# A change to a kernel

A Trainium2 kernel in raw Bass. Each change is traced through the code before it is run; then its result is given, and at the end why.

## The inputs

From the reference program:

~~~python
D_MODEL = 1024
BATCH = 1
SEQ = 256
DEPTH = 2
HEAD_DIM = 64
SWA_Q_HEADS = 8
SWA_KV_HEADS = 2
SWA_G = SWA_Q_HEADS // SWA_KV_HEADS
DSA_Q_HEADS = 8
DSA_KV_HEADS = 1
DSA_G = DSA_Q_HEADS // DSA_KV_HEADS
IDX_HEADS = 8
IDX_DIM = 32
TOPK_MAX = 256
WINDOW = 128
BLOCK = 128
ROPE_THETA = 10000.0
PLE_DIM = 256
MIX_WIDTH = (SWA_Q_HEADS + DSA_Q_HEADS) * HEAD_DIM
D_FF = -(-(8 * D_MODEL) // (3 * 256)) * 256
DN_ALPHA = (2 * DEPTH) ** 0.25
DN_BETA = (8 * DEPTH) ** -0.25
LN_EPS = 1e-5
NEG = -1e30
IN_SIZES = (SWA_Q_HEADS * HEAD_DIM, SWA_KV_HEADS * HEAD_DIM, SWA_KV_HEADS * HEAD_DIM,
            DSA_Q_HEADS * HEAD_DIM, DSA_KV_HEADS * HEAD_DIM, DSA_KV_HEADS * HEAD_DIM,
            IDX_HEADS * IDX_DIM, IDX_DIM, IDX_HEADS)
IN_COLS = sum(IN_SIZES)
MEM_LEN = 256
MLA_HEADS = 8
MLA_NOPE = 64
MLA_ROPE = 32
MLA_V = 64
MLA_Q_RANK = 384
MLA_KV_RANK = 256
ROPE_BASE = 10000.0
NSA_HEADS = 8
NSA_KV_HEADS = 2
NSA_GROUP = NSA_HEADS // NSA_KV_HEADS
NSA_DH = 64
def setup_inputs(seed=0):
    out = dict(first_inputs(seed))
    for name, value in second_inputs(seed + 1).items():
        if name != "x":
            out[name + "_2"] = value
    return out
def setup_inputs(seed=0):
    import zlib
    import numpy as np
    out = dict(_drawn_inputs(seed))
    spreads = {}
    factors = {'attn_sinks': 8.0,
     'idx_k_g': 7.342,
     'idx_k_b': 8.0,
     'ln_in_g_2': 2.711,
     'ln_mem_g_2': 8.0,
     'ln_mem_b_2': 5.586,
     'mla_cq_g_2': 8.0,
     'mla_ckv_g_2': 8.0,
     'nsa_pe_k_2': 8.0,
     'nsa_w1_k_2': 3.11,
     'nsa_b1_k_2': 8.0,
     'nsa_w2_k_2': 3.294,
     'nsa_pe_v_2': 8.0,
     'nsa_b1_v_2': 8.0,
     'ffn_conv_b_2': 6.466}
    for name, (base, spread) in spreads.items():
        noise = np.random.default_rng([zlib.crc32(name.encode()), seed]).standard_normal(out[name].shape)
        drawn = base * np.exp(spread * noise) if base else spread * noise
        out[name] = __import__('jax').numpy.asarray(drawn.astype(out[name].dtype))
    for name, factor in factors.items():
        out[name] = (out[name] * factor).astype(out[name].dtype)
    return out
~~~

## The kernel

This version passes the check below. Parts that the changes do not touch are left out, as marked.

~~~python
from contextlib import ExitStack
import math
import numpy as np
import concourse.bass as bass
from concourse import mybir
F32 = mybir.dt.float32
F32R = mybir.dt.float32r
I32 = mybir.dt.int32
ALU = mybir.AluOpType
ACT = mybir.ActivationFunctionType
AX = mybir.AxisListType
P = 128
S = 256
NT = S // P
D = 1024
KD = D // P
L = 2
TC = 256
FF = 2816
FS = FF // TC
H = 8
DH = 64
# ... lines 23 to 31 left out
IN1_ORDER = (6, 5, 3, 4, 0, 1, 2)
CQ, CKV, KR, NQ, KC, KSL, VSL, KWN, VWN, GL, IN2 = 0, 384, 640, 672, 1184, 1440, 1568, 1696, 1824, 1952, 1976
QR, KVR = 384, 256
# ... lines 35 to 40 stand in the diff
def constants():
# ... lines 42 to 57 left out
    out = {
        "ident": np.eye(P), "causal": causal, "band": band, "alibi": alibi.reshape(P, H * S),
        "cmpbias": cmp.reshape(P, NT * H * (NC + 1)), "valid": valid,
# ... lines 61 to 66 stand in the diff
        return a.rearrange("(k p) n -> p k n", p=P)
    def ffn(block, l, gate, up, down):
# ... lines 69 to 74 left out
        for s in range(1, FS):
# ... lines 76 to 85 stand in the diff
            tiles.append(((1, "pg", l, k), rows(w["w_pg"][l])[:, :, k * TC:(k + 1) * TC]))
        gu = rows(w["w_gu"][l])
        ffn(1, l, gu[:, :, 0:FF], gu[:, :, FF:2 * FF], rows(w["w_down"][l]))
    for l in range(L):
        for k in range(8):
            tiles.append(((2, "in", l, k), rows(w["w_in_2"][l])[:, :, k * TC:min((k + 1) * TC, IN2)]))
        for k in range(2):
            tiles.append(((2, "uq", l, k), rows(w["mla_w_uq_2"][l])[:, :, k * 384:(k + 1) * 384]))
# ... lines 94 to 101 stand in the diff
        ffn(2, l, up[:, :, FF:2 * FF], up[:, :, 0:FF], rows(w["ffn_w_down_2"][l]))
    return tiles, {key: c for c, (key, _) in enumerate(tiles)}
# ... lines 104 to 116 left out
def build(nc, w, c, out):
# ... lines 118 to 123 stand in the diff
        def sb(name, shape, dt=F32):
            return ctx.enter_context(nc.sbuf_tensor(name, [P] + shape, dt))
        def sem(name):
            return ctx.enter_context(nc.semaphore(name))
        with nc.sbuf_tensor("raw", [P, NL, 2048], F32) as raw:
            pass
        wlo = sb("wlo", [NL, 2048], F32R)
        whi = sb("whi", [NW, 2048], F32R)
        xtok = sb("xtok", [NT, D])
        sy = sb("sy", [2, 2048])
        xhi = sb("xhi", [KD, S], F32R)
        xlo = sb("xlo", [KD, S], F32R)
        gb = sb("gb", [2, D])
        r1 = sb("r1", [4096])
        r2 = sb("r2", [4608])
# ... lines 139 to 144 stand in the diff
        band = sb("band", [S])
# ... lines 146 to 167 left out
        memhi = sb("memhi", [KD, S], F32R)
        memlo = sb("memlo", [KD, S], F32R)
# ... lines 170 to 187 left out
        psw = ctx.enter_context(nc.psum_tensor("psw", [P, 4, 512], F32))
        psa = ctx.enter_context(nc.psum_tensor("psa", [P, 4, 512], F32))
# ... lines 190 to 192 left out
        tile_done = sem("tile_done")
# ... lines 194 to 199 left out
        gb_loaded = sem("gb_loaded")
# ... lines 201 to 210 left out
        x_ready = sem("x_ready")
        act_turned = sem("act_turned")
        act_hi = sem("act_hi")
        act_ready = sem("act_ready")
# ... lines 215 to 236 left out
        o_ready = sem("o_ready")
# ... lines 238 to 243 left out
        mem_loaded = sem("mem_loaded")
# ... lines 245 to 268 left out
        cmp_turned = sem("cmp_turned")
# ... lines 270 to 276 stand in the diff
        xexp_done = sem("xexp_done")
# ... lines 278 to 282 left out
        prow = r3[:, 0:5 * P].rearrange("p (j c) -> p j c", j=5)
# ... lines 284 to 290 stand in the diff
        proj1 = r1[:, 0:NT * IN1].rearrange("p (t c) -> p t c", t=NT)
        roped = r2[:, 0:NT * 13 * P].rearrange("p (t c) -> p t c", t=NT)
        omix = r2[:, 0:NT * D].rearrange("p (t c) -> p t c", t=NT)
        headT = r3[:, 0:13 * S].rearrange("p (b s) -> p b s", b=13)
# ... lines 295 to 301 stand in the diff
        proj2 = r1[:, 0:NT * IN2].rearrange("p (t c) -> p t c", t=NT)
        qm = r2[:, 0:NT * H * MD].rearrange("p (t c) -> p t c", t=NT)
# ... lines 304 to 320 left out
        xkT = r1[:, 0:2048].rearrange("p (k s) -> p k s", k=KD)
        xvt = r1[:, 2048:4096].rearrange("p (t d) -> p t d", t=NT)
# ... lines 323 to 329 left out
        def tile_view(buf, n, i):
            ap = tiles[i][1]
            kt, cols = ap.shape[1], ap.shape[2]
            return buf[:, i % n, 0:kt * cols].rearrange("p (k c) -> p k c", k=kt)
# ... lines 334 to 336 left out
        def bank2(ps, b):
# ... lines 338 to 374 stand in the diff
        last_tiles = []
        for l in range(L):
# ... lines 377 to 385 stand in the diff
        const_dmas = [(causal[:], c["causal"]), (band[:], c["band"])]
        for l in range(L):
# ... lines 388 to 414 left out
        block = ctx.enter_context(nc.Block())
        @block.sync
        def _(sp):
            for t in range(NT):
                sp.dma_start(xtok[:, t, :], w["x"][0, t * P:(t + 1) * P, :]).then_inc(x_loaded, 16)
# ... lines 420 to 450 stand in the diff
                    for dst, src in angle_dmas:
                        sp.dma_start(dst, src).then_inc(angles_loaded, 16)
                if i >= 2:
                    for dst, src, loaded in small[0:8]:
# ... lines 455 to 460 stand in the diff
                i = ti[key]
                if i in pool_tiles:
                    pe.wait_ge(lo_pool, sum(1 for x in pool_tiles if x <= i))
                else:
                    pe.wait_ge(lo_ready, i + 1 - sum(1 for x in pool_tiles if x <= i))
                return tile_view(whi, NW, ti[key]), tile_view(wlo, NL, ti[key])
            def product(o, lh, ll, rh, rl, first, last):
                pe.matmul(o, lh, rh, start=first, stop=False)
                pe.matmul(o, lh, rl, start=False, stop=False)
                return pe.matmul(o, ll, rh, start=False, stop=last)
            def by_tokens(key, outs, ah, al, ready=None):
                wh, wl = take(key)
                kt = wh.shape[1]
                for t in range(NT):
                    for k in range(kt):
                        if ready is not None and t == 0 and k % 2 == 0:
                            pe.wait_ge(act_ready, 4 * turn[ready] + k // 2 + 1)
                        tok = slice(t * P, (t + 1) * P)
                        ins = product(outs[t], ah[:, k, tok], al[:, k, tok], wh[:, k, :], wl[:, k, :],
                                      k == 0, k == kt - 1)
                    if key in part and t == 0:
                        ins.then_inc(part_done, 1)
                ins.then_inc(tile_done, 1)
            def by_features(key, bank, ah, al, ready=None):
                wh, wl = take(key)
                kt = wh.shape[1]
                for ch in range(TC // P):
                    for k in range(kt):
                        if ready is not None and ch == 0 and k % 2 == 0:
                            pe.wait_ge(act_ready, 4 * turn[ready] + k // 2 + 1)
                        cols = slice(ch * P, (ch + 1) * P)
                        ins = product(bank[:, ch, :], wh[:, k, cols], wl[:, k, cols], ah[:, k, :], al[:, k, :],
                                      k == 0, k == kt - 1)
                ins.then_inc(tile_done, 1)
# ... lines 495 to 502 left out
            def norm_turns(key, ps, src=xtok):
                pe.wait_ge(x_ready, NT * (norms[key]["n"] + 1))
                turns(src, ps)
            def p_turns(l, bank):
                pe.wait_ge(p_loaded, 16 * (l + 1))
                for kk in range(2):
                    for t in range(NT):
# ... lines 510 to 515 stand in the diff
                for i in range(first, first + count + 2):
                    if i < first + count:
                        u, hf = divmod(i, 2)
                        kind, t = units[u][2:]
# ... lines 520 to 523 left out
                        for b in range(2):
                            for a in range(2):
                                h = a * 4 + hf * 2 + b
# ... lines 527 to 544 stand in the diff
                    if first <= i - 1 < first + count:
                        n = i - 1
                        u, hf = divmod(n, 2)
                        kind, t = units[u][2:]
# ... lines 549 to 587 left out
            for l in range(L):
                pe.wait_ge(p_ready, l + 1)
                wh, wl = take((1, "pp", l, 0))
                for k4 in range(4):
# ... lines 592 to 597 left out
                    ins.then_inc(pp_part if k4 < 3 else tile_done, 1)
                x_in = (1, "in", 0) if l == 0 else (1, "2", l - 1)
                norm_turns(x_in, psa)
                for q, k in enumerate(IN1_ORDER):
# ... lines 602 to 605 left out
                    cols = min(TC, IN1 - k * TC)
# ... lines 607 to 613 stand in the diff
# ... lines 614 to 658 left out
                for k in range(4):
                    bank = bank2(psw, k)
# ... lines 661 to 668 left out
            for l in range(L):
                x_in = (2, "in", 0) if l == 0 else (2, "3", l - 1)
                for k in range(8):
                    if k >= 4:
                        pe.wait_ge(proj2_ready, 8 * l + k - 3)
                    cols = min(TC, IN2 - k * TC)
# ... lines 675 to 685 stand in the diff
# ... lines 686 to 789 left out
                pe.wait_ge(o_ready, unit0(2, l) + 6)
                turns(omix, psw)
# ... lines 792 to 814 stand in the diff
                            ins = pe.matmul(psw[:, 2 * t + h // 2, (h % 2) * S:(h % 2 + 1) * S],
                                            xqT[:, 2 * h + kk, t * P:(t + 1) * P], xkT[:, 2 * h + kk, :],
# ... lines 817 to 842 left out
        def _(act):
            nxt = [0]
            def split(i):
                act.wait_ge(tile_loaded[i % NL], 16 * (i // NL + 1))
                if i >= NW:
                    act.wait_ge(tile_done, i - NW + 1)
                nc.scalar.activation(tile_flat(whi, NW, i), tile_flat(raw, NL, i), ACT.Copy).then_inc(hi_ready, 1)
            def serve(key):
                while nxt[0] <= min(ti[key] + NW, n_tiles - 1):
                    split(nxt[0])
                    nxt[0] += 1
            def turned_hi(key, ps, hi=xhi):
                for b in range(4):
                    act.wait_ge(act_turned, 4 * turn[key] + b + 1)
                    nc.scalar.activation(hi[:, 2 * b:2 * b + 2, :], bank2(ps, b), ACT.Copy).then_inc(act_hi, 1)
# ... lines 858 to 863 stand in the diff
                for i in range(first, first + count + 1):
                    if i < first + count:
                        u, hf = divmod(i, 2)
                        kind, t = units[u][2:]
# ... lines 868 to 873 left out
                        for b in range(2):
                            for a in range(2):
                                h = a * 4 + hf * 2 + b
                                ins = nc.scalar.activation(soft[:, u % 2, h, 0:nk], soft[:, u % 2, h, 0:nk], ACT.Exp,
# ... lines 878 to 883 stand in the diff
                            act.wait_ge(pt_done, m + 1)
                            if m >= 4:
# ... lines 886 to 891 stand in the diff
            split(2)
            nxt[0] = 3
            for l in range(L):
                for k4 in range(4):
                    if k4 < 3:
                        act.wait_ge(pp_part, 3 * l + k4 + 1)
                    else:
                        act.wait_ge(tile_done, ti[(1, "pp", l, 0)] + 1)
                    nc.scalar.activation(ple[:, :, k4 * TC:(k4 + 1) * TC], bank2(psw, k4),
                                         ACT.Copy).then_inc(pp_ready, 1)
# ... lines 902 to 906 left out
                for q, k in enumerate(IN1_ORDER):
                    cols = min(TC, IN1 - k * TC)
                    act.wait_ge(tile_done, ti[(1, "in", l, k)] + 1)
# ... lines 910 to 915 stand in the diff
                        nc.scalar.activation(pcol[:, j, 0:n], psa[:, 2 + j // 4, (j % 4) * P:(j % 4) * P + n], ACT.Copy)
# ... lines 917 to 941 left out
                for s in range(FS + 1):
                    f = FS * l + s
                    if s < FS:
# ... lines 945 to 947 left out
                        act.wait_ge(tile_done, ti[(1, "g", l, s)] + 1)
# ... lines 949 to 951 left out
                    if s == FS and l + 1 < L:
                        p_high(l + 1, 2 * ((l + 1) * FS % 2))
                    if s >= 1:
                        serve((1, "d", l, s - 1))
            for l in range(L):
                turned_hi((2, "in", 0) if l == 0 else (2, "3", l - 1), psw)
                for k in range(8):
                    cols = min(TC, IN2 - k * TC)
                    act.wait_ge(tile_done, ti[(2, "in", l, k)] + 1)
# ... lines 961 to 968 stand in the diff
# ... lines 969 to 975 left out
                for j in range(2):
                    act.wait_ge(tile_done, ti[(2, "uq", l, j)] + 1)
# ... lines 978 to 1005 left out
                for b in range(4):
                    act.wait_ge(mla_turned, 8 * l + b + 5)
                    nc.scalar.activation(mkT[0:MD, 2 * b:2 * b + 2, :], bank2(psa, b)[0:MD], ACT.Copy).then_inc(mla_ready, 1)
# ... lines 1009 to 1012 left out
                nc.scalar.activation(pcT, psa[:, 0, :].rearrange("p (j q) -> p j q", j=4), ACT.Copy).then_inc(cmp_pT, 1)
                attention(2, l)
# ... lines 1015 to 1033 stand in the diff
                    serve((2, "xq", l, k))
# ... lines 1035 to 1073 left out
        def _(dve):
# ... lines 1075 to 1080 left out
            def serve(key):
                while nxt[0] <= min(ti[key] + NW, n_tiles - 1):
                    if nxt[0] not in pool_tiles:
                        split(nxt[0])
                    nxt[0] += 1
            def norm(key, x, chunks, before=lambda t: None):
                nm = norms[key]
                for t in range(NT):
                    before(t)
                    dve.drain()
# ... lines 1091 to 1098 stand in the diff
                    dve.drain()
                    v.scalar_tensor_tensor(out=x[:, t, :], in0=x[:, t, :], scalar=rstd[:, t:t + 1],
                                           in1=nm["place"][:, 1, :], op0=ALU.mult, op1=ALU.add).then_inc(x_ready, 1)
            def half_stats(x, t):
                for half in range(2):
                    v.bn_stats(stats[:, t, half, :], x[:, t, half * 512:(half + 1) * 512])
            def turned_lo(key, ps, hi=xhi, lo=xlo):
                for b in range(4):
                    dve.wait_ge(act_hi, 4 * turn[key] + b + 1)
                    ks = slice(2 * b, 2 * b + 2)
                    v.tensor_tensor(lo[:, ks, :], bank2(ps, b), hi[:, ks, :].bitcast(F32),
                                    ALU.subtract).then_inc(act_ready, 1)
# ... lines 1111 to 1155 left out
            def residual_norm(keys, norm_key):
                def piece(k, ts, ps):
# ... lines 1158 to 1163 left out
                for k in range(3):
                    dve.wait_ge(tile_done, ti[keys[k]] + 1)
# ... lines 1166 to 1172 stand in the diff
                    piece(3, slice(t, t + 1), residual_banks(keys[3])[t].unsqueeze(1))
                norm(norm_key, xtok, 4, last)
            def ffn_norm(block, l, norm_key, join):
                key = (block, "d", l, FS - 1)
                def last(t):
                    if t == 0:
                        dve.wait_ge(part_done, part[key])
                    else:
                        dve.wait_ge(tile_done, ti[key] + 1)
# ... lines 1182 to 1234 left out
            for l in range(L):
# ... lines 1236 to 1241 left out
                for q, k in enumerate(IN1_ORDER):
# ... lines 1243 to 1267 left out
                    if q == 2:
                        for t in range(NT):
# ... lines 1270 to 1272 left out
                            rope(x, cos32[:, t, :], sin32[:, t, :], a, b, [
                                (roped[:, t, 10 * P:12 * P].rearrange("p (h d) -> p h d", h=8), lambda z: z[:, 0:8, :]),
# ... lines 1275 to 1280 stand in the diff
                            x = proj1[:, t, QB:QB + 576].rearrange("p (h d) -> p h d", h=9)
                            a = t1[:, 0:576].rearrange("p (h d) -> p h d", h=9)
                            b = t2[:, 0:576].rearrange("p (h d) -> p h d", h=9)
                            rope(x, cos64[:, t, :], sin64[:, t, :], a, b, [
                                (roped[:, t, 5 * P:9 * P].rearrange("p (r a d) -> p a r d", a=2, d=DH),
                                 lambda z: z[:, 0:8, :].rearrange("p (a r) d -> p a r d", a=2)),
                                (roped[:, t, 9 * P:10 * P].rearrange("p (h d) -> p h d", h=2),
                                 lambda z: z[:, 8:9, :].broadcast_to([P, 2, DH]))]).then_inc(qkb_roped, 1)
# ... lines 1289 to 1318 left out
                def finish(u, kind, t):
# ... lines 1320 to 1322 left out
                    v.reciprocal(rden[:, u % 2, :], den[:, u % 2, :])
# ... lines 1324 to 1330 stand in the diff
                turned_lo((1, "mix", l), psw)
# ... lines 1332 to 1375 left out
            for l in range(L):
                turned_lo((2, "in", 0) if l == 0 else (2, "3", l - 1), psw)
                for k in range(8):
                    serve((2, "in", l, k))
                    if k == 2:
# ... lines 1381 to 1401 left out
# ... lines 1402 to 1412 stand in the diff
                    v.tensor_copy(cT_hi[:, ks, :], ctmp[:, ks, :])
# ... lines 1414 to 1497 left out
                def finish2(u, kind, t):
# ... lines 1499 to 1505 stand in the diff
                        return
# ... lines 1507 to 1510 left out
                    v.tensor_tensor(omix[:, t, 512:1024], omix[:, t, 512:1024], otmp[:], ALU.add).then_inc(o_ready, 1)
# ... lines 1512 to 1523 stand in the diff
                    dve.wait_ge(xs_done, NT * l + t + 1)
# ... lines 1525 to 1574 left out
        def _(pool):
            g = nc.gpsimd
            def norm_scale(key):
                for t in range(NT):
# ... lines 1579 to 1586 stand in the diff
                                        tile_flat(whi, NW, i).bitcast(F32), ALU.subtract).then_inc(lo_pool, 1)
# ... lines 1588 to 1590 left out
            pool.wait_ge(tables_ready, 1)
# ... lines 1592 to 1597 stand in the diff
                t2 = pt[:, 2:4, :].rearrange("p a b -> p (a b)")[:, 384:1024].rearrange("p (h d) -> p h d", h=10)
                for t in range(NT):
# ... lines 1600 to 1606 left out
                                    t2[:, 0:8, :].rearrange("p (a r) d -> p a r d", a=2), ALU.add)
# ... lines 1608 to 1613 stand in the diff
                if l == L - 1:
                    norm_scale((2, "in", 0))
                low_parts(ti[(1, "d", l, FS - 1)])
# ... lines 1617 to 1624 stand in the diff
# ... lines 1625 to 1627 left out
                for e in range(2):
# ... lines 1629 to 1635 stand in the diff
                low_parts(ti[(2, "d", l, FS - 1)])
# ... lines 1637 to 1660 left out
~~~

## The check

Each version is built for the chip and then run in the instruction-level simulator with its race detector on. The run must end, and the outputs must be finite and agree with the reference within bounds. A version can fail by a data race, a semaphore race, a deadlock, NaN or inf, wrong values, a read of memory that it has not written, or a refusal by the build. The simulator fills memory that was never written with NaN and refuses most reads of bytes that still belong to an earlier tile.

## Change 1, to the kernel above

~~~diff
--- before.py
+++ after.py
@@ -35,6 +35,8 @@
 NC = 15
 MD = 96
 KVW = 160
+SLOTS1 = (0, 1, 2, 3, 4, 5, 6, 7)
+SLOTS2 = (0, 1, 2, 4, 6, 7, 8, 10)
 NL = 5
 NW = 3
 SWA, DSA, SLC, WIN, MLA = "swa", "dsa", "slc", "win", "mla"
@@ -61,6 +63,8 @@
         "inv": np.broadcast_to(inv, (P, 32)), "mcos": np.cos(ang), "msin": np.sin(ang),
     }
     return {k: np.ascontiguousarray(v, dtype=np.float32) for k, v in out.items()}
+def during_attention(block, l):
+    return [(block - 1, 4 * l + k) for k in range(4)]
 def plan_tiles(w):
     tiles = []
     def rows(a):
@@ -76,10 +80,14 @@
             gu(s)
             d(s - 1)
         d(FS - 1)
+    def memory_tiles(block, l):
+        for lm, k in during_attention(block, l):
+            tiles.append(((2, "kv", lm, k), rows(w["xa_wkv_2"][lm])[:, :, k * TC:(k + 1) * TC]))
     for l in range(L):
         tiles.append(((1, "pp", l, 0), rows(w["w_pp"][l])))
         for k in IN1_ORDER:
             tiles.append(((1, "in", l, k), rows(w["w_in"][l])[:, :, k * TC:min((k + 1) * TC, IN1)]))
+        memory_tiles(1, l)
         for k in range(4):
             tiles.append(((1, "o", l, k), rows(w["w_o"][l])[:, :, k * TC:(k + 1) * TC]))
         for k in range(4):
@@ -94,8 +102,8 @@
         tiles.append(((2, "ukv", l, 0), rows(w["mla_w_ukv_2"][l])))
         tiles.append(((2, "w1", l, 0), rows(w["nsa_w1_k_2"][l])))
         tiles.append(((2, "w1", l, 1), rows(w["nsa_w1_v_2"][l])))
-        for name, key, n in (("out", "w_out_2", 4), ("kv", "xa_wkv_2", 8), ("xq", "xa_wq_2", 4),
-                             ("xo", "xa_wo_2", 4)):
+        memory_tiles(2, l)
+        for name, key, n in (("out", "w_out_2", 4), ("xq", "xa_wq_2", 4), ("xo", "xa_wo_2", 4)):
             for k in range(n):
                 tiles.append(((2, name, l, k), rows(w[key][l])[:, :, k * TC:(k + 1) * TC]))
         up = rows(w["ffn_w_up_2"][l])
@@ -118,6 +126,11 @@
     tiles, ti = plan_tiles(w)
     units, chunk0 = plan_units()
     n_tiles = len(tiles)
+    slots = {1: SLOTS1, 2: SLOTS2}
+    def memory_slot(block, l, step):
+        if step not in slots[block]:
+            return None
+        return 16 * (block - 1) + 8 * l + slots[block].index(step)
     def unit0(block, l):
         return next(u for u, x in enumerate(units) if x[0] == block and x[1] == l)
     with ExitStack() as ctx:
@@ -139,6 +152,7 @@
         r3 = sb("r3", [4096])
         rt = sb("rt", [2048])
         pt = sb("pt", [4, 512])
+        plo = sb("plo", [512], F32R)
         rr = sb("rr", [2560], F32R)
         ident = sb("ident", [P])
         causal = sb("causal", [S])
@@ -270,7 +284,10 @@
         cmp_pT = sem("cmp_pT")
         cmp_pv = sem("cmp_pv")
         cmp_o = sem("cmp_o")
-        kv_ready = sem("kv_ready")
+        kv_part = sem("kv_part")
+        kv_staged = sem("kv_staged")
+        kv_stored = sem("kv_stored")
+        kv_loaded = sem("kv_loaded")
         xq_ready = sem("xq_ready")
         xs_done = sem("xs_done")
         xmax_done = sem("xmax_done")
@@ -284,7 +301,7 @@
         angs = r3[:, 1024:1024 + 6 * NT * 32].rearrange("p (j c) -> p j c", j=6)
         iscore = r3[:, 13 * S:13 * S + NT * S].rearrange("p (t k) -> p t k", t=NT)
         dmask = r2[:, NT * 13 * P:NT * 13 * P + NT * S].rearrange("p (t k) -> p t k", t=NT)
-        memory = r2[:, 0:NT * D].rearrange("p (t d) -> p t d", t=NT)
+        memory = sy[:, 1, :].rearrange("p (t d) -> p t d", t=NT)
         gb2 = r3[:, 0:2 * D].rearrange("p (i d) -> p i d", i=2)
         gbm = r3[:, 2 * D:4 * D].rearrange("p (i d) -> p i d", i=2)
         soft = sy[:].rearrange("p b (h k) -> p b h k", h=H)
@@ -295,7 +312,9 @@
         relu = sy[:, 1, :].rearrange("p (h k) -> p h k", h=H)
         ple = rt[:].rearrange("p (t d) -> p t d", t=NT)
         ptok = pt[:, 0, :].rearrange("p (t d) -> p t d", t=NT)
-        pT_hi, pT_lo = memhi[:, 0:2, :], memlo[:, 0:2, :]
+        pT_hi = rr[:, 2048:2560].rearrange("p (k s) -> p k s", k=2)
+        pT_lo = plo[:].rearrange("p (k s) -> p k s", k=2)
+        stage = [r1[:, 3584:4096].rearrange("p (b c) -> p b c", b=2), gb[:, 1, 512:1024].rearrange("p (b c) -> p b c", b=2)]
         hidh = rr[:, 0:1024].rearrange("p (b c s) -> p b c s", b=2, c=2)
         hidl = rr[:, 1024:2048].rearrange("p (b c s) -> p b c s", b=2, c=2)
         alibi = rt[:].rearrange("p (h k) -> p h k", h=H)
@@ -338,37 +357,36 @@
             return ps[:, b, :].rearrange("p (t c) -> p t c", t=2)
         def residual_banks(key):
             k = key[3]
-            split_tile = k == 3 and key in part
-            return [bank2(psw, k)[:, 0, :], bank2(psa, 0)[:, 1, :] if split_tile else bank2(psw, k)[:, 1, :]]
+            return [bank2(psw, k)[:, 0, :], bank2(psa, 0)[:, 1, :] if k == 3 else bank2(psw, k)[:, 1, :]]
         def bc(ap, n):
             return ap.unsqueeze(1).broadcast_to([P, n, ap.shape[1]])
         def bci(ap, n):
             return ap.unsqueeze(2).broadcast_to([P, ap.shape[1], n])
         norms = {}
         def add_norm(key, g, b, place=gb):
-            norms[key] = dict(n=len(norms), g=g, b=b, place=place)
+            norms[key] = dict(n=len(norms), g=g, b=b, place=place, loads=sum("g" in x for x in norms.values()) + 1)
         add_norm((1, "in", 0), w["ln_in_g"], w["ln_in_b"])
+        norms[(2, "mem", 0)] = dict(n=1, place=gbm)
         for l in range(L):
             add_norm((1, "1", l), w["ln1_g"][l], w["ln1_b"][l])
             add_norm((1, "2", l), w["ln2_g"][l], w["ln2_b"][l])
         add_norm((2, "in", 0), w["ln_in_g_2"], w["ln_in_b_2"], gb2)
-        add_norm((2, "mem", 0), w["ln_mem_g_2"], w["ln_mem_b_2"], gbm)
         for l in range(L):
             add_norm((2, "1", l), w["ln1_g_2"][l], w["ln1_b_2"][l])
             add_norm((2, "2", l), w["ln2_g_2"][l], w["ln2_b_2"][l])
             add_norm((2, "3", l), w["ln3_g_2"][l], w["ln3_b_2"][l])
-        gb_before = {0: [(1, "in", 0)]}
+        gb_before = {0: (1, "in", 0)}
         for l in range(L):
-            gb_before[ti[(1, "in", l, IN1_ORDER[6])]] = [(1, "1", l)]
-            gb_before[ti[(1, "g", l, 2)]] = [(1, "2", l)]
-            gb_before[ti[(2, "kv", l, 1)]] = [(2, "1", l)]
-            gb_before[ti[(2, "xo", l, 0)]] = [(2, "2", l)]
-            gb_before[ti[(2, "g", l, 3)]] = [(2, "3", l)]
-        gb_before[ti[(1, "g", 1, 4)]] = [(2, "in", 0), (2, "mem", 0)]
-        turn_keys = [(1, "in", 0)]
+            gb_before[ti[(1, "in", l, IN1_ORDER[6])]] = (1, "1", l)
+            gb_before[ti[(1, "g", l, 2)]] = (1, "2", l)
+            gb_before[ti[(2, "xq", l, 1)]] = (2, "1", l)
+            gb_before[ti[(2, "xo", l, 0)]] = (2, "2", l)
+            gb_before[ti[(2, "g", l, 3)]] = (2, "3", l)
+        gb_before[ti[(1, "g", 1, 4)]] = (2, "in", 0)
+        turn_keys = [(1, "in", 0), (2, "mem", 0)]
         for l in range(L):
             turn_keys += [(1, "mix", l), (1, "1", l)] + ([(1, "2", l)] if l + 1 < L else [])
-        turn_keys += [(2, "in", 0), (2, "mem", 0)]
+        turn_keys += [(2, "in", 0)]
         for l in range(L):
             turn_keys += [(2, "mix", l), (2, "1", l), (2, "xa", l), (2, "2", l)] + ([(2, "3", l)] if l + 1 < L else [])
         turn = {key: e for e, key in enumerate(turn_keys)}
@@ -377,9 +395,11 @@
             last_tiles += [(1, "o", l, 3), (1, "d", l, FS - 1)]
         for l in range(L):
             last_tiles += [(2, "out", l, 3), (2, "xo", l, 3), (2, "d", l, FS - 1)]
-        part = {key: q + 1 for q, key in enumerate(x for x in last_tiles if x[1] != "out")}
-        pool_tiles = [1, 2] + [ti[key] + q for key in last_tiles if key[1] != "out" for q in (2, 3)]
-        pool_tiles = [i for i in pool_tiles if i < n_tiles]
+        part = {key: q + 1 for q, key in enumerate(last_tiles)}
+        pool_tiles = [1, 2] + [ti[key] + q for key in last_tiles for q in (2, 3)]
+        pool_tiles += [ti[(2, "kv", l, k)] + NW for l in range(L) for k in range(8)]
+        pool_tiles = sorted(i for i in pool_tiles if i < n_tiles)
+        kv_halves = nc.dram_tensor("kv_halves", (L * 8 * 2, P, TC), F32, kind="Internal").ap()
         angle_dmas = [(inv[:], c["inv"])]
         angle_dmas += [(pos_i[:, t:t + 1], w["positions"][0, t * P:(t + 1) * P].rearrange("(p o) -> p o", o=1))
                        for t in range(NT)]
@@ -420,31 +440,41 @@
             sp.dma_start(ident[:], c["ident"]).then_inc(ident_loaded, 16)
             def load_gb(key):
                 x = norms[key]
-                if x["place"] is not gb:
+                if x["place"] is gb2:
                     sp.wait_ge(x_ready, NT * (norms[(1, "1", 1)]["n"] + 1))
-                elif x["n"]:
+                elif x["place"] is gb and x["n"]:
                     sp.wait_ge(x_ready, NT * x["n"])
                 sp.dma_start(x["place"][:, 0, :], x["g"].partition_broadcast(P)).then_inc(gb_loaded, 16)
                 sp.dma_start(x["place"][:, 1, :], x["b"].partition_broadcast(P)).then_inc(gb_loaded, 16)
             small = [(dst, src, consts_loaded) for dst, src in const_dmas]
             small += [(dst, src, params_loaded) for dst, src in param_dmas]
             for i in range(n_tiles):
-                for norm_key in gb_before.get(i, []):
-                    if tiles[i][0][1] == "kv":
-                        sp.wait_ge(o_ready, unit0(2, tiles[i][0][2]) + 6)
-                    load_gb(norm_key)
+                key = tiles[i][0]
+                if key[1] == "xq" and key[3] == 1:
+                    l = key[2]
+                    sp.wait_ge(o_ready, unit0(2, l) + 6)
+                    sp.wait_ge(kv_stored, 16 * 8 * (L + l + 1))
+                    load_gb(gb_before[i])
+                    mine = kv_halves[16 * l:16 * (l + 1)]
+                    sp.dma_start(xkT, mine[0:8].rearrange("n p s -> p n s")).then_inc(kv_loaded, 16)
+                    for t in range(NT):
+                        sp.dma_start(xvt[:, t, :].rearrange("p (k c) -> p k c", k=4),
+                                     mine[8 + t:16:2].rearrange("k p c -> p k c")).then_inc(kv_loaded, 16)
+                elif i in gb_before:
+                    load_gb(gb_before[i])
                 if i >= NL:
                     sp.wait_ge(tile_done, i - NL + 1)
-                key = tiles[i][0]
                 if key == (1, "d", 1, FS - 1):
                     sp.wait_ge(hid_ready, FS + 5)
                     sp.dma_start(rt[:], c["alibi"]).then_inc(alibi_loaded, 16)
-                if key == (1, "g", 1, 5):
+                if i == 2:
                     for t in range(NT):
                         sp.dma_start(memory[:, t, :], w["mem_2"][0, t * P:(t + 1) * P, :]).then_inc(mem_loaded, 16)
+                    for j, vec in enumerate((w["ln_mem_g_2"], w["ln_mem_b_2"])):
+                        sp.dma_start(gbm[:, j, :], vec.partition_broadcast(P)).then_inc(mem_loaded, 16)
                 if key[1] == "pp":
                     if key[2] >= 1:
-                        sp.wait_ge(x_ready, NT * 2 * key[2])
+                        sp.wait_ge(x_ready, NT * (norms[(1, "1", key[2] - 1)]["n"] + 1))
                     sp.dma_start(ptok, w["p"][key[2], 0].rearrange("(t p) d -> p t d", p=P)).then_inc(p_loaded, 16)
                 sp.dma_start(tile_view(raw, NL, i), tiles[i][1]).then_inc(tile_loaded[i % NL], 16)
                 if i == 0:
@@ -455,6 +485,7 @@
                         sp.dma_start(dst, src).then_inc(loaded, 16)
                     small = small[8:]
             sp.wait_ge(stored, 16 * NT)
+            sp.wait_ge(kv_stored, 16 * 16 * L)
         @block.tensor
         def _(pe):
             def take(key):
@@ -510,6 +541,23 @@
                         ins = pe.transpose(psw[:, bank, kk * S + t * P:kk * S + (t + 1) * P],
                                            ptok[:, t, kk * P:(kk + 1) * P], ident[:])
                 ins.then_inc(p_turned, 1)
+            def memory_half(n):
+                key, half = (2, "kv", n // 16, n // 2 % 8), n % 2
+                if half == 0:
+                    wh, wl = take(key)
+                else:
+                    wh, wl = tile_view(whi, NW, ti[key]), tile_view(wlo, NL, ti[key])
+                if n:
+                    pe.wait_ge(kv_staged, n)
+                piece = slice(half * P, (half + 1) * P)
+                for k in range(KD):
+                    if key[3] < 4:
+                        ins = product(psa[:, 3, 0:TC], wh[:, k, piece], wl[:, k, piece], memhi[:, k, :],
+                                      memlo[:, k, :], k == 0, k == KD - 1)
+                    else:
+                        ins = product(psa[:, 3, 0:TC], memhi[:, k, piece], memlo[:, k, piece], wh[:, k, :],
+                                      wl[:, k, :], k == 0, k == KD - 1)
+                ins.then_inc(tile_done if half else kv_part, 1)
             def attention(block, l, qT, kT, v, ready=lambda kind, t: None):
                 first = 2 * unit0(block, l)
                 count = 2 * sum(1 for x in units if x[0] == block and x[1] == l)
@@ -527,18 +575,21 @@
                                 ins = pe.matmul(psw[:, 2 * (i % 2) + a, b * S:b * S + nk],
                                                 qT(kind, h, t), kT(kind, h, nk), start=True, stop=True)
                         ins.then_inc(scores_done, 1)
+                    n = memory_slot(block, l, i - first)
+                    if n is not None:
+                        memory_half(n)
                     if i - 2 >= first:
                         n = i - 2
                         u, hf = divmod(n, 2)
                         kind, t = units[u][2:]
                         pe.wait_ge(pt_ready, chunk0[n + 1])
-                        if hf == 0 and u >= 2:
-                            pe.wait_ge(o_ready, u - 1)
+                        if hf == 0 and u >= 1:
+                            pe.wait_ge(o_ready, u)
                         blk = [(b, a, kb) for b in range(2) for a in range(2) for kb in range(t + 1)]
                         for q, (b, a, kb) in enumerate(blk):
                             h = a * 4 + hf * 2 + b
                             m = chunk0[n] + q // 4
-                            ins = pe.matmul(psa[:, 2 + u % 2, h * DH:(h + 1) * DH],
+                            ins = pe.matmul(psa[:, 2, h * DH:(h + 1) * DH],
                                             pt[:, m % 4, (q % 4) * P:(q % 4 + 1) * P], v(kind, h, kb),
                                             start=(kb == 0), stop=(kb == t))
                         ins.then_inc(pv_done, 1)
@@ -607,7 +658,10 @@
                     bank = bank2(psw, q % 4)
                     by_tokens((1, "in", l, k), [bank[:, t, 0:cols] for t in range(NT)], xhi, xlo,
                               x_in if q == 0 else None)
+                    if l == 0 and q == 5:
+                        norm_turns((2, "mem", 0), psa, memory)
                 if l == 0:
+                    pe.wait_ge(act_ready, 4 * (turn[(2, "mem", 0)] + 1))
                     pe.wait_ge(params_loaded, 16 * n_param_dmas)
                     for j, n in enumerate(param_rows):
                         ins = pe.transpose(psa[:, 2 + j // 4, (j % 4) * P:(j % 4) * P + n], prow[0:n, j, :],
@@ -675,11 +729,7 @@
                     bank = bank2(psw, k % 4)
                     by_tokens((2, "in", l, k), [bank[:, t, 0:cols] for t in range(NT)], xhi, xlo,
                               x_in if k == 0 else None)
-                    if l == 0 and k == 5:
-                        norm_turns((2, "mem", 0), psa, memory)
                 pe.wait_ge(c_normed, l + 1)
-                if l == 0:
-                    pe.wait_ge(act_ready, 4 * (turn[(2, "mem", 0)] + 1))
                 for b in range(3):
                     for kk in range(2 if b < 2 else 1):
                         for t in range(NT):
@@ -792,23 +842,11 @@
                 for k in range(4):
                     by_tokens((2, "out", l, k), residual_banks((2, "out", l, k)), xhi, xlo,
                               (2, "mix", l) if k == 0 else None)
-                def memory_product(k):
-                    if k >= 4:
-                        pe.wait_ge(kv_ready, 8 * l + k - 3)
-                    bank = bank2(psa, k % 4)
-                    if k < 4:
-                        by_features((2, "kv", l, k), bank, memhi, memlo)
-                    else:
-                        by_tokens((2, "kv", l, k), [bank[:, t, :] for t in range(NT)], memhi, memlo)
-                for k in range(2):
-                    memory_product(k)
-                norm_turns((2, "1", l), psw)
-                for k in range(2, 8):
-                    memory_product(k)
+                norm_turns((2, "1", l), psa)
                 for k in range(4):
                     by_features((2, "xq", l, k), bank2(psw, k), xhi, xlo, (2, "1", l) if k == 0 else None)
                 pe.wait_ge(xq_ready, 4 * (l + 1))
-                pe.wait_ge(kv_ready, 8 * (l + 1))
+                pe.wait_ge(kv_loaded, 48 * (l + 1))
                 for t in range(NT):
                     for h in range(4):
                         for kk in range(2):
@@ -858,6 +896,16 @@
             def p_high(l, bank):
                 act.wait_ge(p_turned, l + 1)
                 nc.scalar.activation(pT_hi, bank2(psw, bank), ACT.Copy).then_inc(p_hi, 1)
+            def memory_store(n, place):
+                if n % 2:
+                    act.wait_ge(tile_done, ti[(2, "kv", n // 16, n // 2 % 8)] + 1)
+                else:
+                    act.wait_ge(kv_part, n // 2 + 1)
+                if n >= 2:
+                    act.wait_ge(kv_stored, 16 * (n - 1))
+                nc.scalar.activation(place, psa[:, 3, 0:TC], ACT.Copy).then_inc(kv_staged, 1)
+                act.wait_ge(kv_staged, n + 1)
+                act.dma_start(kv_halves[n], place).then_inc(kv_stored, 16)
             def attention(block, l):
                 first = 2 * unit0(block, l)
                 count = 2 * sum(1 for x in units if x[0] == block and x[1] == l)
@@ -878,6 +926,9 @@
                                                            bias=nmx[:, u % 2, h:h + 1], scale=1.0,
                                                            accum_out=den[:, u % 2, h:h + 1])
                         ins.then_inc(exp_done, 1)
+                    half = memory_slot(block, l, i - first)
+                    if half is not None:
+                        memory_store(half, stage[block - 1][:, half % 2, :])
                     if i - 1 >= first:
                         n = i - 1
                         for m in range(chunk0[n], chunk0[n + 1]):
@@ -886,6 +937,8 @@
                                 owner = max(x for x in range(len(chunk0) - 1) if chunk0[x] <= m - 4)
                                 act.wait_ge(pv_done, owner + 1)
                             nc.scalar.activation(pt[:, m % 4, :], psa[:, m % 2, :], ACT.Copy).then_inc(pt_ready, 1)
+                    if half is not None and half % 2:
+                        serve((2, "kv", half // 16, half // 2 % 8))
             split(0)
             p_high(0, 0)
             split(1)
@@ -910,6 +963,8 @@
                     nc.scalar.activation(proj1[:, :, k * TC:k * TC + cols], bank2(psw, q % 4)[:, :, 0:cols],
                                          ACT.Copy).then_inc(proj_ready, 1)
                     serve((1, "in", l, k))
+                    if l == 0 and q == 5:
+                        turned_hi((2, "mem", 0), psa, memhi)
                 if l == 0:
                     act.wait_ge(params_turned, 1)
                     for j, n in enumerate(param_rows):
@@ -961,8 +1016,6 @@
                     nc.scalar.activation(proj2[:, :, k * TC:k * TC + cols], bank2(psw, k % 4)[:, :, 0:cols],
                                          ACT.Copy).then_inc(proj2_ready, 1)
                     serve((2, "in", l, k))
-                    if l == 0 and k == 5:
-                        turned_hi((2, "mem", 0), psa, memhi)
                 for b in range(3):
                     act.wait_ge(c_turned, 3 * l + b + 1)
                     for kk in range(2 if b < 2 else 1):
@@ -1015,19 +1068,7 @@
                 turned_hi((2, "mix", l), psw)
                 for k in range(4):
                     serve((2, "out", l, k))
-                def memory_evac(k):
-                    act.wait_ge(tile_done, ti[(2, "kv", l, k)] + 1)
-                    if k < 4:
-                        nc.scalar.activation(xkT[:, 2 * k:2 * k + 2, :], bank2(psa, k % 4), ACT.Copy).then_inc(kv_ready, 1)
-                    else:
-                        nc.scalar.activation(xvt[:, :, (k - 4) * TC:(k - 3) * TC], bank2(psa, k % 4),
-                                             ACT.Copy).then_inc(kv_ready, 1)
-                    serve((2, "kv", l, k))
-                for k in range(2):
-                    memory_evac(k)
-                turned_hi((2, "1", l), psw)
-                for k in range(2, 8):
-                    memory_evac(k)
+                turned_hi((2, "1", l), psa)
                 for k in range(4):
                     act.wait_ge(tile_done, ti[(2, "xq", l, k)] + 1)
                     nc.scalar.activation(xqT[:, 2 * k:2 * k + 2, :], bank2(psw, k), ACT.Copy).then_inc(xq_ready, 1)
@@ -1091,8 +1132,8 @@
                     v.bn_aggr(meanvar[:, t, :], stats[:, t, 0:chunks, :])
                     dve.drain()
                     v.tensor_scalar(vare[:, t:t + 1], meanvar[:, t, 1:2], LN_EPS, None, ALU.add).then_inc(ln_var, 1)
-                    if t == 0:
-                        dve.wait_ge(gb_loaded, 32 * (nm["n"] + 1))
+                    if t == 0 and "loads" in nm:
+                        dve.wait_ge(gb_loaded, 32 * nm["loads"])
                     v.scalar_tensor_tensor(out=x[:, t, :], in0=x[:, t, :], scalar=meanvar[:, t, 0:1],
                                            in1=nm["place"][:, 0, :], op0=ALU.subtract, op1=ALU.mult)
                     dve.wait_ge(ln_rstd, NT * nm["n"] + t + 1)
@@ -1166,7 +1207,7 @@
                     piece(k, slice(0, NT), bank2(psw, k))
                     serve(keys[k])
                 def last(t):
-                    if t == 0 and keys[3] in part:
+                    if t == 0:
                         dve.wait_ge(part_done, part[keys[3]])
                     else:
                         dve.wait_ge(tile_done, ti[keys[3]] + 1)
@@ -1275,6 +1316,11 @@
                                 (roped[:, t, 12 * P:13 * P].rearrange("p (h d) -> p h d", h=4),
                                  lambda z: z[:, 8:9, :].broadcast_to([P, 4, 32]))]).then_inc(qki_roped, 1)
                             dve.drain()
+                    if l == 0 and q == 3:
+                        dve.wait_ge(mem_loaded, 16 * (NT + 2))
+                        norm((2, "mem", 0), memory, 2, lambda t: half_stats(memory, t))
+                    if l == 0 and q == 5:
+                        turned_lo((2, "mem", 0), psa, memhi, memlo)
                     if q == 4:
                         dve.wait_ge(proj_ready, 7 * l + 4)
                         for t in range(NT):
@@ -1324,7 +1370,7 @@
                     dve.drain()
                     c0 = 0 if kind == SWA else H * DH
                     v.tensor_tensor(omix[:, t, c0:c0 + H * DH].rearrange("p (h d) -> p h d", h=H),
-                                    psa[:, 2 + u % 2, :].rearrange("p (h d) -> p h d", h=H),
+                                    psa[:, 2, :].rearrange("p (h d) -> p h d", h=H),
                                     bci(rden[:, u % 2, :], DH), ALU.mult).then_inc(o_ready, 1)
                 sc = DH ** -0.5
                 attention(1, l, mask, {SWA: sc, DSA: sc}, finish, top)
@@ -1402,11 +1448,6 @@
                         dve.drain()
                         v.tensor_tensor(krope[:, :, 0:16], tm[0], tm[1], ALU.subtract)
                         v.tensor_tensor(krope[:, :, 16:32], tm[2], tm[3], ALU.add)
-                    if l == 0 and k == 3:
-                        dve.wait_ge(mem_loaded, 16 * NT)
-                        norm((2, "mem", 0), memory, 2, lambda t: half_stats(memory, t))
-                    if l == 0 and k == 5:
-                        turned_lo((2, "mem", 0), psa, memhi, memlo)
                 for b in range(3):
                     dve.wait_ge(c_v, 3 * l + b + 1)
                     ks = slice(2 * b, min(2 * b + 2, 5))
@@ -1499,7 +1540,7 @@
                     rd = rden[:, u % 2, :]
                     v.reciprocal(rd, den[:, u % 2, :])
                     dve.drain()
-                    ps = psa[:, 2 + u % 2, :].rearrange("p (h d) -> p h d", h=H)
+                    ps = psa[:, 2, :].rearrange("p (h d) -> p h d", h=H)
                     if kind == MLA:
                         v.tensor_tensor(omix[:, t, 0:512].rearrange("p (h d) -> p h d", h=H), ps, bci(rd, DH),
                                         ALU.mult).then_inc(o_ready, 1)
@@ -1512,12 +1553,8 @@
                 attention(2, l, mask2, {SLC: DH ** -0.5, WIN: DH ** -0.5, MLA: MD ** -0.5}, finish2)
                 turned_lo((2, "mix", l), psw)
                 residual_norm([(2, "out", l, k) for k in range(4)], (2, "1", l))
+                turned_lo((2, "1", l), psa)
                 serve((2, "out", l, 3))
-                for k in range(2):
-                    serve((2, "kv", l, k))
-                turned_lo((2, "1", l), psw)
-                for k in range(2, 8):
-                    serve((2, "kv", l, k))
                 for k in range(4):
                     serve((2, "xq", l, k))
                 for t in range(NT):
@@ -1579,8 +1616,8 @@
                     pool.wait_ge(ln_var, NT * norms[key]["n"] + t + 1)
                     g.tensor_tensor(rstd[:, t:t + 1], vare[:, t:t + 1], mhalf[:, t:t + 1],
                                     ALU.pow).then_inc(ln_rstd, 1)
-            def low_parts(c):
-                for i in (c + 2, c + 3):
+            def low_parts(c, after=(2, 3)):
+                for i in [c + q for q in after]:
                     if i < n_tiles:
                         pool.wait_ge(hi_ready, i + 1)
                         g.tensor_tensor(tile_flat(wlo, NL, i), tile_flat(raw, NL, i),
@@ -1592,6 +1629,8 @@
             for l in range(L):
                 pool.wait_ge(ki_var, l + 1)
                 g.tensor_tensor(rstd[:, 0:NT], vare[:, 0:NT], mhalf[:, 0:NT], ALU.pow).then_inc(ki_rstd, 1)
+                if l == 0:
+                    norm_scale((2, "mem", 0))
                 pool.wait_ge(proj_ready, 7 * (l + 1))
                 pool.wait_ge(p_ready, l + 1)
                 t1 = pt[:, 1:3, :].rearrange("p a b -> p (a b)")[:, 0:640].rearrange("p (h d) -> p h d", h=10)
@@ -1608,6 +1647,8 @@
                     g.tensor_tensor(roped[:, t, 4 * P:5 * P].rearrange("p (h d) -> p h d", h=2),
                                     t1[:, 8:10, :], t2[:, 8:10, :], ALU.add).then_inc(qka_roped, 1)
                     pool.drain()
+                for lm, k in during_attention(1, l):
+                    low_parts(ti[(2, "kv", lm, k)], (NW,))
                 norm_scale((1, "1", l))
                 low_parts(ti[(1, "o", l, 3)])
                 norm_scale((1, "2", l))
@@ -1617,8 +1658,6 @@
             for l in range(L):
                 pool.wait_ge(c_var, l + 1)
                 g.tensor_tensor(rstdc[:], varc[:], mhalf[:], ALU.pow).then_inc(c_rstd, 1)
-                if l == 0:
-                    norm_scale((2, "mem", 0))
                 pool.wait_ge(proj2_ready, 8 * l + 5)
                 for t in range(NT):
                     ins = g.tensor_copy(nqp[:, t, :].rearrange("p (r g d) -> p g r d", r=4, g=2),
@@ -1629,7 +1668,10 @@
                     ins = g.tensor_copy(kdup[:, :, :, e, :],
                                         proj2[:, :, KC:KC + 256].rearrange("p t (q d) -> p t q d", q=4))
                 ins.then_inc(kd_ready, 1)
+                for lm, k in during_attention(2, l):
+                    low_parts(ti[(2, "kv", lm, k)], (NW,))
                 norm_scale((2, "1", l))
+                low_parts(ti[(2, "out", l, 3)])
                 norm_scale((2, "2", l))
                 low_parts(ti[(2, "xo", l, 3)])
                 norm_scale((2, "3", l))
~~~

### Trace

1. Hunks in order.
- SLOTS1/SLOTS2 and `during_attention` are added, and the kv tiles move between "in" and "o" (block 1) and before "out" (block 2).
- `memory_slot` numbers 32 halves.
- `plo` adds 2048 bytes. `kv_ready` becomes kv_part, kv_staged, kv_stored and kv_loaded.
- `memory` moves to sy[:,1], pT moves to rr/plo, and `stage` is r1[3584:4096] for block 1 and gb[:,1,512:1024] for block 2.
- Every k == 3 tile of `residual_banks` is now split, with half its output in psa bank 0.
- The mem norm becomes n=1. Loads are counted apart, turn keys move, and pool_tiles grows.
- A DRAM tensor `kv_halves` is added.
- SP gets new waits and reloads. PE gets `memory_half` in psa bank 3, and PV keeps only bank 2.
- ACT gets `memory_store`. The mem norm moves to q 3 and q 5 of block 1. The (2,"1") turns use psa. Pool gets more low parts.

2. Half numbering. Block 1 gives n=0..7 (l=0) and 8..15 (l=1), both with `n // 16` = 0. Block 2 gives 16..23 and 24..31 for layer 1. `during_attention(1, l)` plans (0, 4l+k), and n=8 gives k = 8//2%8 = 4. Tiles and halves agree. Block 1 has 8 steps, slots 0..7. Block 2 has 12, the last slot 10, inside both the PE and ACT loops.

3. Layout of the reload. Halves 0..7 are [feature, token] chunks, and `xkT` takes n as chunk 2k+half. Values are `mine[8 + t:16:2]`: for t=1 they are 9, 11, 13, 15, the second token half of k=4..7. The shapes match [P,4,256]. SP waits for `16 * 8 * (L + l + 1)`: 384 at l=0, which is all 24 halves issued by then, and 512 at l=1. `kv_loaded` gains 3*16 per layer, and PE waits for 48(l+1). The DRAM write-to-read edge closes.

4. Norm counting. n runs in0=0, mem=1, (1,"1",0)=2, (1,"2",0)=3, up to (2,"in",0)=6. loads for (1,"1",0) is 2, hence 64, matching its second pair. Its SP wait is x_ready 4, so the mem norm must finish before SP passes the q=6 tile (i=7). The DVE does that norm at q=3 on tiles already loaded. `mem_loaded` waits 64: two rows plus two vectors. Pool calls `norm_scale` for mem after `ki_rstd`, and the DVE reaches ki before q=3. No cycle shows.

5. Mem turns. PE turns memory after q=5 into psa. The earlier psa turns were released by act_ready at q=0. ACT and DVE serve turn 1 at q=5, and PE waits act_ready 8 before the param transposes. memhi/memlo are therefore complete before `memory_half(0)`. gbm at r3[2048:4096] is read at q=3, before headT can be needed.

6. Pool tiles. With kv at i0..i0+3, NW adds i0+3..i0+6, and "o" 3 (i0+7) adds i0+9 and i0+10. They are distinct and in ascending pool order. The DVE has served to i0+2 at the last "in" tile, and pool supplies i0+3 after ACT's `serve` of kv 0. PE's `lo_pool` count matches.

7. Attention pipeline. `memory_half(n)` waits kv_staged n, raised by ACT at the preceding store. ACT's store n waits kv_part or tile_done from that half, which PE issues before PV. So PE and ACT never wait on each other's later step. PSUM bank 3 passes from PE to ACT through kv_part/tile_done and back through kv_staged. Bank 2 is reused on `o_ready, u`, meaning finish(u-1). The DVE's point of calling finish is left out, so its lag cannot be checked.

8. Space. The printed large buffers are: wlo 40960, whi 24576, xtok 8192, sy 16384, xhi+xlo 16384, gb 8192, r1 16384, r2 18432, r3 16384, rt+pt 16384, rr 10240, ident/causal/band 2560 and mem 16384, totalling 211456. plo brings 213504, against 212992 by the Trainium skill's SBUF page. More tensors are hidden in the passing code, so the builder's actual limit and the total are not settled by the printed lines. A risk remains.

9. Does the shared `kv_stored` guard the stage slot? Store n waits 16(n-1) with DMAs n-2 and n-1 possibly in flight. For n=2 it waits 16, while DMA 1 can contribute increments before DMA 0 is complete. The Trainium skill's DMA page says one semaphore for two DMAs in flight can pass early. The old kernel's gb_loaded wait of 192, with the mem loads queued behind on SP, had the same shape, which suggests the check may order one queue's increments. This is a real hardware weakness and a possible C.

10. Who orders the last block-1 stores against the next use of r1? n=14 and n=15 are issued as `act.dma_start(kv_halves[n], place)`, reading r1[3584:3840] and r1[3840:4096]. The last block-1 wait is at n=15, `16 * (n - 1)` = 224, so it covers DMAs 0..13. The next waits on kv_stored are ACT's at n=16 (240, in block 2 attention) and SP's at "xq" 1 (384). The semaphore is new, so every use stands in the diff.

11. Block 2, l=0 writes `proj1`'s successor, `proj2 = r1[:, 0:NT * IN2]`, that is 3952 columns, before its attention. For t=1 and k=6 the columns are 1976+1536=3512 to 3768, and for k=7 they are 3768 to 3952. So k=6 overwrites part of stage 0, and k=7 overwrites the rest of it and 112 columns of stage 1. The writer is ACT's `activation(proj2[...])`, which waits only on `tile_done`. Issue on ACT's queue does not order DMA completion. DMAs 14 and 15 still count as readers, so the write after read is unordered. In time they lie a whole FFN apart, so values would survive.

12. The same question for block 1, l=1: proj1 ends at 2*1704=3408, below 3584, so it is clear. For gb in block 2, SP waits kv_stored before `load_gb`, so it is closed. The r1 handover alone has no such wait.

13. Forecast: values, counts and ring order come out consistent. The unordered pair in steps 10 and 11 exists on every schedule and should be reported as a race between the stores of halves 14 and 15 and proj2. The semaphore sharing in step 9 and the space in step 8 rank behind it. A detector working by elapsed time would let it pass.

Verdict before the run: it fails with a data race (chance of passing: 39 in 100).

### Result

The version deadlocked.

~~~text
DeadlockException: Deadlock detected!
simulate(): machine quiescent with 42 timeline(s) still parked — deadlock:
  core 0 I-111: parked on SemWait { wait: SyncWait { sync_type: semaphore, id: 125, ant_name: Some("x_ready"), wait_mode: sem_ge_imm, wait_value: Some(4), wait_reg: None }, receive_overhead_ns: 0 }
  core 0 I-12475: parked on SemWait { wait: SyncWait { sync_type: semaphore, id: 102, ant_name: Some("tile_loaded2"), wait_mode: sem_ge_imm, wait_value: Some(32), wait_reg: None }, receive_overhead_ns: 4 }
  core 0 I-14521: parked on SemWait { wait: SyncWait { sync_type: semaphore, id: 105, ant_name: Some("hi_ready"), wait_mode: sem_ge_imm, wait_value: Some(8), wait_reg: None }, receive_overhead_ns: 7 }
  core 0 I-17039: parked on SemWait { wait: SyncWait { sync_type: semaphore, id: 121, ant_name: Some("ln_var"), wait_mode: sem_ge_imm, wait_value: Some(3), wait_reg: None }, receive_overhead_ns: 35 }
[cut]
~~~

## Trying a fix

Step 4 missed a cycle. The four printed waits (the rest is cut) are: SP on `x_ready` 4, in `load_gb` before tile 7; ACT on `tile_loaded2` 32, `split(7)`; `hi_ready` 8, DVE's low part of tile 7; Pool on `ln_var` 3, the memory norm. Serving q=3, tile 4, reaches 4 + NW = 7. SP withholds tile 7 until the memory norm ends, but the change put that norm at q == 3, likely behind that serve. Its `x_ready` must come before DVE asks for tile 7: q == 2 serves only to 6, and its block already follows the key statistics that Pool handles first. Moving the load of `gb` would also do, but alters the loading order. The other added SP wait, at xq 1, has no such cycle. A separate line supplies the wait that step 11 found missing.

~~~diff
--- before.py
+++ after.py
@@ -1011,4 +1011,5 @@
             for l in range(L):
                 turned_hi((2, "in", 0) if l == 0 else (2, "3", l - 1), psw)
+                act.wait_ge(kv_stored, 16 * 8 * (L + l))
                 for k in range(8):
                     cols = min(TC, IN2 - k * TC)
@@ -1317,5 +1318,5 @@
                                  lambda z: z[:, 8:9, :].broadcast_to([P, 4, 32]))]).then_inc(qki_roped, 1)
                             dve.drain()
-                    if l == 0 and q == 3:
+                    if l == 0 and q == 2:
                         dve.wait_ge(mem_loaded, 16 * (NT + 2))
                         norm((2, "mem", 0), memory, 2, lambda t: half_stats(memory, t))
~~~

DVE finishes the memory norm before tile 7 is requested, so SP can load `gb` and then tile 7. ACT's added waits are 256 and 384, exactly the stores issued by then, so they cannot block. Risks behind the deadlock are the shared `kv_stored` of step 9, bank 3 of `psa` being written at step 0 of attention, and left-out uses of `sy`, `rr` and `r1`. Those leave the outcome about even. Chance of passing: 50 in 100.

The patched version failed with a semaphore race.

~~~text
SemaphoreRace: Activation (I-12566) waits for semaphore $189 kv_stored >= 16, which can be met by Activation (I-12542) (incremented it to 16) and also by Activation (I-12552) (incremented it to 32): on hardware the wait may pass after either.
~~~

### A second try, on top of the first

The run ended in another fault: the first one, the deadlock, no longer shows, and a fault that it hid does. It is the one of step 9. I-12566 waits for `kv_stored` 16, which is `16 * (n - 1)` at n = 2. Store 0, I-12542, takes the count to 16. Store 1, I-12552, was issued without any wait on store 0, so its increments are ordered neither after this wait nor after those of store 0 and can fill the count. The form repeats for most later n. Before store n exactly n stores are issued, so the wait can be `16 * n` from n = 1 on: it counts all of them and leaves none in flight, and frees the older stage slot as well. The waits for 256, 384 and 512 already count every store issued by then. One semaphore per slot would also do, but takes more lines.

~~~diff
--- before.py
+++ after.py
@@ -902,6 +902,6 @@
                 else:
                     act.wait_ge(kv_part, n // 2 + 1)
-                if n >= 2:
-                    act.wait_ge(kv_stored, 16 * (n - 1))
+                if n >= 1:
+                    act.wait_ge(kv_stored, 16 * n)
                 nc.scalar.activation(place, psa[:, 3, 0:TC], ACT.Copy).then_inc(kv_staged, 1)
                 act.wait_ge(kv_staged, n + 1)
~~~

Each store's increments now follow a wait for all earlier ones, so no uncounted increment can meet the threshold. The n stores awaited are already issued and depend on nothing later, so no cycle arises. No buffer or count is added. What remains is the left-out code: other users of bank 3 of `psa` before the first half, and of `sy`, `rr` and `r1`, could still race. Chance of passing: 68 in 100.

The patched version passed the check.

The pass confirms both cures together; the patched version was not run on a chip. `16 * n` adds more order than needed: it gives up overlap between a store and the copy into the other stage slot, which a semaphore per slot would keep. No run tested the r1 wait alone, so it is not proven. "The other added SP wait" overlooks the `kv_stored` wait after SP's loop. Where Pool handles the key statistics relative to q == 2 rests partly on left-out lines.

## Why change 1 failed

A count wait placed ahead of a load must be reachable without the tile it holds back, and the lookahead in `serve` makes DVE want that tile early. Before the change `(1, "1", 0)` was numbered 1, so `load_gb` asked for NT*1=2, already met by the input norm. The memory norm reads `gbm` and never guarded `gb`; only its place in the numbering raised the wait. The Trainium skill's page on debugging hangs names unsatisfiable waits as a hang cause, so a chip would hang too (not run).

The second fault has its own rule: an increment that a wait did not count is safe if it is ordered after the wait or after the increments counted. A shared issuing queue does not give that, since a DMA's packets may be spread over engines. Before the change nothing was stored here: ACT copied straight into `xkT` and `xvt`, with `kv_ready` raised by the copies themselves.

The trace in hindsight. Step 4 found the wait of 4 before i=7, then said "The DVE does that norm at q=3 on tiles already loaded" and ended with "No cycle shows"; both are false. It assumed that q=3 needs only tile 4. Step 6 used the right lookahead for the last "in" tile.

Step 9's arithmetic was right, and the first try's run reported that race. Its guess that the check orders one queue's increments was wrong. Step 10 then said that 224 "covers DMAs 0..13", which step 9's own argument contradicts, since DMA 14 was in flight. Steps 10 and 11 named an unordered reuse of r1; the patched version adds a wait for it, but no run reported that race, as the deadlock came first.

Step 13's forecast that the counts come out consistent was false, and its verdict named a data race where the run deadlocked. Step 8's space doubt is settled: the version built.

To carry over. When a norm is inserted into a shared count, recompute every wait derived from its index, and follow each loader wait through the prefetch distance (`ti[key] + NW`) to check that the awaited work does not itself need the tile held back. When DMAs share a semaphore, check every increment that a wait does not count: it is safe if it is ordered after the wait or after the increments that the wait counts.
